# A change to a kernel

A Trainium2 kernel in raw Bass. Each change is traced through the code before it is run; then its result is given, and at the end why.

## The inputs

From the reference program:

~~~python
D_MODEL = 1024
BATCH = 1
SEQ = 128
DEPTH = 2
DEC_BATCH = 1
DEC_SEQ = 256
PAST_LEN = 128
GRID_W = 64
Q_BLOCK = 128
ROPE_BASE = 10000.0
EPS = 1e-6
N_EVEN = (DEPTH + 1) // 2
N_ODD = DEPTH // 2
CONV_CH = D_MODEL // 2
CONV_WIDTH = 31
CONV_PAD = CONV_WIDTH // 2
MLA_HEADS = 8
MLA_NOPE = 64
MLA_ROPE = 32
MLA_QK = MLA_NOPE + MLA_ROPE
MLA_V = 64
MLA_Q_RANK = 384
MLA_KV_RANK = 256
EVEN_IN = 2 * CONV_CH + MLA_Q_RANK + MLA_KV_RANK + MLA_ROPE
EVEN_OUT = CONV_CH + MLA_HEADS * MLA_V
DIFF_HEADS = 8
DIFF_DK = 64
DIFF_DV = 2 * DIFF_DK
DIFF_OUT = DIFF_HEADS * DIFF_DV
N_GROUPS = 4
EXPERTS_PER_GROUP = 8
N_EXPERTS = N_GROUPS * EXPERTS_PER_GROUP
TOP_K_IN_GROUP = 2
EXPERT_FF = 256
kernel_name = "hybrid_diffusion_conv_mla_diffattn_hmoe_step"
~~~

The reference program's inputs, by name, type and shape:

~~~text
x_prompt: float32 [1, 128, 1024]
x_sample: float32 [1, 256, 1024]
cache_mla_ckv: float32 [1, 1, 128, 256]
cache_mla_krope: float32 [1, 1, 128, 32]
cache_diff_k: float32 [1, 1, 128, 8, 2, 64]
cache_diff_v: float32 [1, 1, 128, 8, 128]
c: float32 [1, 1024]
c_ctx: float32 [1024]
ada_w: float32 [2, 1024, 6144]
ada_b: float32 [2, 6144]
norm1_g: float32 [2, 1024]
norm2_g: float32 [2, 1024]
ev_w_in: float32 [1, 1024, 1696]
ev_conv_w: float32 [1, 31, 512]
ev_conv_b: float32 [1, 512]
ev_conv_ln_g: float32 [1, 512]
ev_conv_ln_b: float32 [1, 512]
ev_q_norm_g: float32 [1, 384]
ev_w_qb: float32 [1, 384, 768]
ev_kv_norm_g: float32 [1, 256]
ev_w_kvb: float32 [1, 256, 1024]
ev_qn_g: float32 [1, 96]
ev_kn_g: float32 [1, 96]
ev_w_o: float32 [1, 1024, 1024]
od_w_qkv: float32 [1, 1024, 3072]
od_qn_g: float32 [1, 64]
od_kn_g: float32 [1, 64]
od_lambda_q1: float32 [1, 64]
od_lambda_k1: float32 [1, 64]
od_lambda_q2: float32 [1, 64]
od_lambda_k2: float32 [1, 64]
od_subln_g: float32 [1, 128]
od_w_o: float32 [1, 1024, 1024]
moe_wg: float32 [2, 1024, 4]
moe_bg: float32 [2, 4]
moe_we: float32 [2, 1024, 32]
moe_be: float32 [2, 32]
moe_w_gate: float32 [2, 32, 1024, 256]
moe_w_up: float32 [2, 32, 1024, 256]
moe_w_down: float32 [2, 32, 256, 1024]
~~~

## The kernel

This version passes the check below. Parts that the changes do not touch are left out, as marked.

~~~python
import math
from contextlib import ExitStack
import numpy as np
import concourse.bass as bass
from concourse import mybir
ALU = mybir.AluOpType
ACT = mybir.ActivationFunctionType
AX = mybir.AxisListType
F32 = mybir.dt.float32
U32 = mybir.dt.uint32
I32 = mybir.dt.int32
P = 128
D = 1024
KD = D // P
DEPTH = 2
CTX, LAT = 128, 256
TOK = CTX + LAT
NT = TOK // P
EPS = 1e-6
CH, TAPS = 512, 31
NCH, PADC = CH // P, TAPS // 2
# ... lines 22 to 26 left out
NG, EPG, NE, FF = 4, 8, 32, 256
ROWS = 64
HALF = ROWS // 2
FURTHER = TOK // ROWS
PAIRS = 2 * TOK
FIXED = 2
STATIC = 4
STATIC_TILES = STATIC // 2
GROUPS = 8
IN_GROUP = 3
LAST_GROUP = NE - STATIC - GROUPS * IN_GROUP
TILES = STATIC_TILES + GROUPS + 1
FURTHER_CODE = TILES * P
RING = 6
BUFFERS = 2
PLACES = 4
PAIR_ROUNDS = KD // 2
SLOT = 2048
CONVW = PADC + CTX + PADC + LAT + PADC
# ... lines 46 to 54 left out
M_WORK, M_EQ, M_SEL, M_SEL2, M_ONE1, M_ONE2, M_BOTH, M_PLACE, M_RANK = range(9)
# ... lines 56 to 73 left out
    def add(self, name, reader, own=None):
        self.at[name] = len(self.names)
        if own:
            self.own_sem[name] = own
        self.filled_count.append((self.filled_count[-1] if self.filled_count else 0) + (0 if own else 1))
        self.names.append(name)
        self.reader.append(reader)
        self.read[reader] += 1
        self.count.append(self.read[reader])
KEY_TILES = (1, 2, 0, 3)
def is_large(n):
    return n < STATIC or (n < NE - LAST_GROUP and (n - STATIC) % IN_GROUP == 0)
def tile_of(n):
    return n // 2 if n < STATIC else min(STATIC_TILES + (n - STATIC) // IN_GROUP, TILES - 1)
def first_of_tile(q):
    return 2 * q if q < STATIC_TILES else STATIC + IN_GROUP * (q - STATIC_TILES)
def row_in_tile(n):
    i = n - first_of_tile(tile_of(n))
    if n < STATIC:
# ... lines 93 to 100 stand in the diff
PAIRS_OF_MAPS = HEADS * NT
TURN_LAG, OUT_LAG = 2, 3
# ... lines 103 to 245 left out
def hybrid_trunk(nc, ins, tables, outs):
# ... lines 247 to 252 left out
    sorted_rows = nc.dram_tensor("sorted_rows", (PAIRS + ROWS, D), F32, kind="Internal").ap()
    with ExitStack() as ctx:
# ... lines 255 to 257 left out
        def sem(name):
            if name not in sems:
                sems[name] = ctx.enter_context(nc.semaphore(name))
            return sems[name]
# ... lines 262 to 267 left out
        h_and_rows = sb("h_and_rows", [P, 3 * KD * TOK])
# ... lines 269 to 275 left out
        a7 = sb("a7", [P, 1536 + NCH * CONVW])
# ... lines 277 to 283 left out
        ident = sb("ident", [P, P])
        ones = sb("ones", [P, P])
        below = sb("below", [P, P])
# ... lines 287 to 294 left out
        pTbuf = sb("pTbuf", [P, 4, 3, P])
        small = sb("small", [P, 8, 64])
# ... lines 297 to 307 left out
        head_gains = small[:, 4, 0:2]
        further_code = lam[:, 7:8]
        starts = sb("starts", [P, FURTHER * NE], I32)
# ... lines 311 to 316 stand in the diff
        sgate = a6[0:ROWS, 0:BUFFERS * FF].rearrange("p (b f) -> p b f", b=BUFFERS)
        hid = a6[0:ROWS, BUFFERS * FF:2 * BUFFERS * FF].rearrange("p (b f) -> p b f", b=BUFFERS)
        hidT = a6[:, 2 * BUFFERS * FF:2 * BUFFERS * FF + 2 * BUFFERS * ROWS].rearrange("p (b j r) -> p b j r", b=BUFFERS, j=2)
# ... lines 320 to 323 left out
        htok = xtok
# ... lines 325 to 346 left out
        o_o = a7[:, 0:NT * D].rearrange("p (t n) -> p t n", t=NT)
        maps = a1[:, :].rearrange("p (b m k) -> p b m k", b=4, m=MAPS)
        scaled_router = a4[:, 0:2 * KD * 64].rearrange("p (j c e) -> p j c e", j=2, c=KD)
        zs = a4[:, 1024:1024 + TOK]
        router_bias = a4[:, 1408:1408 + NT * (NG + NE)].rearrange("p (t e) -> p t e", t=NT)
        shift_row = a4[0:2, 1516:1516 + 2 * (NG + NE)].rearrange("p (j e) -> p j e", j=2)
# ... lines 353 to 358 stand in the diff
               for b in (pbuf.rearrange("p b k -> p (b k)"), pTbuf.rearrange("p b j k -> p (b j k)"))]
        y_further = a5[0:ROWS, 3 * D:4 * D]
        spread = a6[:, 2 * BUFFERS * FF + 2 * BUFFERS * ROWS:2 * BUFFERS * FF + 2 * BUFFERS * ROWS + 2 * TOK + BUFFERS * TOK]
        fixedT = spread[:, 0:KD * P].rearrange("p (c r) -> p c r", c=KD)
# ... lines 363 to 365 left out
        pair_codes = a7[:, 4 * TOK:4 * TOK + NE // 2]
        pair_rows = a7[:, 4 * TOK + NE:8 * TOK + NE]
        picks = pair_rows[:, 0:NT * P].rearrange("p (t r) -> p t r", t=NT)
        lane = pair_rows[:, NT * P:NT * P + P]
# ... lines 370 to 381 stand in the diff
        first_further = pTbuf[:, 2, 1:3, :].rearrange("p a b -> p (a b)")[:, 0:FURTHER * NE].rearrange("p (j e) -> p j e", e=NE)
        gsub, gexp, geq, grank, gone, gpen = (rt[:, 9, NT * NG * i:NT * NG * i + NT * NG] for i in range(6))
# ... lines 384 to 406 left out
        def expert_sem(l, n, k):
            return slot_sem(expert_piece(l, n, k)) if n % PLACES < 2 else sem(f"{('third', 'fourth')[n % PLACES - 2]}{k}_landed")
# ... lines 409 to 417 left out
                eng.wait_ge(sem("filled"), groups.filled_count[groups.at[name]])
        def psum(name):
            if name[0] == "final":
                return bank[NT * name[2] + name[1]][:, :]
            return bank[groups.at[name] % 8][:, :]
        def mcol(l, s, c, j):
            return mod[:, l, s, c, j:j + 1]
        def col(i):
# ... lines 426 to 442 left out
        def _(sp):
            def load_piece(i, src, width):
                sp.dma_start(slot(i)[:, 0:width].rearrange("p (k n) -> p k n", k=src.shape[1]), src).then_inc(slot_sem(i), 16)
            def free(i):
                if i >= RING and i - RING in last_reader:
                    is_filled(sp, last_reader[i - RING])
                elif i >= RING:
                    sp.wait_ge(sem("down_filled"), NE - PLACES + 2)
# ... lines 451 to 465 left out
            def expert_loads(l):
                def weights(n, which):
                    e = sp.value_load(slots[0:1, n:n + 1], min_val=0, max_val=NE - 1) if n >= STATIC else n
                    for k in which:
                        w, used = ((e_gate, "gate_up_filled"), (e_up, "gate_up_filled"), (e_down, "down_filled"))[k]
                        into, arrived = expert_slot(l, n, k), expert_sem(l, n, k)
                        if n >= PLACES:
                            sp.wait_ge(sem(used), NE * l + n - PLACES + 1)
                        elif n < 2:
                            free(expert_piece(l, n, k))
                        if k == 2:
                            sp.dma_start(into.rearrange("p (k n) -> p k n", k=2),
                                         w[l, bass.ds(e, 1)].rearrange("e (k p) n -> (e p) k n", p=P)).then_inc(arrived, 16)
                        else:
                            sp.dma_start(into, w[l, bass.ds(e, 1)].rearrange("e (p k) n -> (e p) (k n)", p=P)).then_inc(arrived, 16)
# ... lines 481 to 484 left out
                weights(2, (0, 1, 2))
                weights(3, (0, 1, 2))
# ... lines 487 to 494 stand in the diff
                def loads(j, e, i):
                    first = sp.value_load(starts[0:1, bass.ds(i, 1)], min_val=0, max_val=PAIRS)
                    loaded = sem(f"further{l}_loaded")
                    if not (isinstance(i, int) and i == 0):
                        sp.wait_ge(sem(f"further{l}_added"), PAIR_ROUNDS * i)
                    sp.dma_start(te_further, sorted_rows[bass.ds(first, ROWS), :]).then_inc(loaded, 16)
                    for k, w in enumerate((e_gate, e_up)):
                        sp.dma_start(ring[:, k, :], w[l, bass.ds(e, 1)].rearrange("e (p k) n -> (e p) (k n)", p=P)).then_inc(loaded, 16)
                    sp.dma_start(ring[:, 2, :].rearrange("p (k n) -> p k n", k=2),
                                 e_down[l, bass.ds(e, 1)].rearrange("e (k p) n -> (e p) k n", p=P)).then_inc(loaded, 16)
# ... lines 505 to 555 left out
        def _(pe):
# ... lines 557 to 564 left out
            def product(out, pairs, last=False, ready=None):
                for k, (lhsT, rhs) in enumerate(pairs):
                    if ready:
                        ready(k)
                    mm = pe.matmul(out, lhsT, rhs, start=(k == 0), stop=(k == len(pairs) - 1))
                if last:
                    mm.then_inc(sem("filled"), 1)
# ... lines 572 to 577 left out
                mm.then_inc(sem("filled"), 1)
# ... lines 579 to 599 left out
                mm.then_inc(sem("filled"), 1)
# ... lines 601 to 605 left out
                mm.then_inc(sem("filled"), 1)
# ... lines 607 to 610 left out
                mm.then_inc(sem("filled"), 1)
# ... lines 612 to 624 left out
                mm.then_inc(sem("filled"), 1)
# ... lines 626 to 790 left out
            def routing(l):
# ... lines 792 to 796 left out
                for b in range(2):
# ... lines 798 to 802 left out
                    if b == 0:
# ... lines 804 to 808 left out
                        product(out[0:NE, 0:2], [(rt[:, M_BOTH, NE * t:NE * t + NE], ones[:, 0:2]) for t in range(NT)], True)
                pe.wait_ge(sem("picked"), l + 1)
                is_read(pe, ("htok", l, NT - 1, 1))
                def gather(b):
                    out = opened(("rowsT", l, b))
                    for j in range(4):
                        product(out[:, P * j:P * j + P], [(htok[:, t, 4 * b + j:D:KD], picks[:, t, :]) for t in range(NT)], j == 3)
                gather(0)
# ... lines 817 to 823 stand in the diff
                pe.wait_ge(sem("places_compared"), l + 1)
                for i in range(2):
                    product(out[0:1, NE * i:NE * i + NE], [(expert_values[0:NE, i:i + 1], at_place[0:NE, :])], i == 1)
# ... lines 827 to 837 left out
                mm.then_inc(sem("filled"), 1)
                is_filled(pe, ("first", l))
                pe.nop().then_inc(sem("gate_up_filled"), 1)
            def experts(l):
                work = work_banks(l)
                base = NE * l
                def gate_up(n):
                    w = []
# ... lines 846 to 853 stand in the diff
                        for k in range(2):
                            if is_large(n):
                                mm = pe.matmul(work[1][ROWS * k:ROWS * k + ROWS, 0:FF], rows[:, c, :], w[k][:, c, :],
                                               start=(c == 0), stop=(c == KD - 1), tile_position=(0, ROWS * k))
                            else:
                                for h in range(2):
                                    q = ROWS * k + HALF * h
                                    mm = pe.matmul(work[1][q:q + HALF, 0:P], rows[:, c, 0:HALF], w[k][:, c, P * h:P * h + P],
                                                   start=(c == 0), stop=(c == KD - 1), tile_position=(0, q))
                    mm.then_inc(sem("gate_up_filled"), 1)
                def await_hid(n):
                    pe.wait_ge(sem("hid_ready"), base + n + 1)
                    if base + n:
                        pe.wait_ge(sem("hidT_ready"), base + n)
# ... lines 868 to 871 left out
                def down(n):
                    w = expert_slot(l, n, 2)
                    pe.wait_ge(expert_sem(l, n, 2), expert_landed(l, n, 2))
                    pe.wait_ge(sem("hidT_ready"), base + n + 1)
                    if base + n:
                        pe.wait_ge(sem("y_copied"), base + n)
# ... lines 878 to 889 left out
                def spread_out(q, rounds):
                    q_all = TILES * l + q
                    if rounds and rounds[0] == 0:
                        pe.wait_ge(sem("y_copied"), base + (first_of_tile(q + 1) if q + 1 < TILES else NE))
                        pe.wait_ge(sem("weights_placed"), q_all + 1)
                    for r in rounds:
                        if PAIR_ROUNDS * q_all + r > 1:
                            pe.wait_ge(sem("spread_added"), PAIR_ROUNDS * q_all + r - 1)
                        for i in range(2):
                            mm = pe.matmul(work[4 + 2 * (r % 2) + i][:, 0:TOK], y_pair[q % BUFFERS][:, P * (2 * r + i):P * (2 * r + i + 1)],
                                           weights_at[q % BUFFERS], start=True, stop=True)
                        mm.then_inc(sem("spread_filled"), 1)
                def turn_sorted(tiles):
                    for i in tiles:
                        pe.wait_ge(sem(f"sorted{i}_loaded"), 16 * (l + 1))
                        if i > 1:
                            pe.wait_ge(sem("sorted_by_vector"), PAIRS // P * l + i - 1)
# ... lines 907 to 913 stand in the diff
                        await_hid(n)
                        hid_turn(n)
# ... lines 916 to 924 stand in the diff
                    for i in range(NT):
# ... lines 926 to 945 stand in the diff
                down(NE - 1)
                spread_out(TILES - 1, (0, 1, 2, 3))
                def further_turn(i):
                    pe.wait_ge(sem(f"further{l}_loaded"), 64 * i + 64)
                    for c in range(KD):
                        mm = pe.matmul(work[0][:, ROWS * c:ROWS * c + ROWS], te_further[:, c:D:KD], ident[0:ROWS, 0:ROWS], start=True, stop=True)
                    mm.then_inc(sem(f"further{l}_rows_turned"), 1)
                    pe.wait_ge(sem(f"further{l}_rowsT"), i + 1)
                    for k in range(2):
                        w = ring[:, k, :].rearrange("p (k n) -> p k n", k=KD)
                        for c in range(KD):
                            mm = pe.matmul(work[1 + k][0:ROWS, 0:FF], teT[0][:, c, :], w[:, c, :], start=(c == 0), stop=(c == KD - 1))
# ... lines 958 to 1009 left out
        def _(act):
# ... lines 1011 to 1014 left out
            def done(ins):
                ins.then_inc(sem("read_by_scalar"), 1)
# ... lines 1017 to 1055 left out
            def head_std(l, i, buf, rows, width, view=None):
                act.activation(scratch[:, 0:rows * width], buf, ACT.Square).then_inc(sem("head_squares"), 1)
# ... lines 1058 to 1065 left out
            def diff_attention():
                first = len(attention_units(0))
                for scores, combined, turned, out_of in diff_steps():
                    if scores is not None:
                        n = P if scores % NT == 0 else 3 * P
                        for m in range(MAPS):
                            u = MAPS * scores + m
                            act.wait_ge(sem("negmax_ready"), first + u + 1)
# ... lines 1074 to 1092 left out
                act.activation(small[:, 1, 0:NT * HEADS], small[:, 0, 0:NT * HEADS], ACT.Sqrt, bias=eps[:, 0:1]).then_inc(sem("output_stds"), 1)
            def experts(l):
                work = work_banks(l)
                base = NE * l
                def silu(n):
                    act.wait_ge(sem("gate_up_filled"), base + n + 1)
                    if base + n >= BUFFERS:
                        act.wait_ge(sem("hid_ready"), base + n - 1)
                    gate = psum(("first", l)) if n == 0 else work[1]
                    width = FF if is_large(n) else P
                    act.activation(sgate[:, n % BUFFERS, 0:width], gate[0:ROWS, 0:width], ACT.Silu).then_inc(sem("silu_done"), 1)
                def hid_copy(n):
                    act.wait_ge(sem("hid_turned"), base + n + 1)
                    width = 2 * ROWS if is_large(n) else ROWS
                    act.activation(hidT[:, n % BUFFERS, :, :].rearrange("p j r -> p (j r)")[:, 0:width], work[2][:, 0:width],
                                   ACT.Copy).then_inc(sem("hidT_ready"), 1)
                def y_copy(n):
                    act.wait_ge(sem("down_filled"), base + n + 1)
                    q, row = tile_of(n), row_in_tile(n)
                    earlier = TILES * l + q - 1
                    if earlier > 0:
                        act.wait_ge(sem("spread_filled"), PAIR_ROUNDS * earlier)
                    rows, width = (ROWS, 512) if is_large(n) else (HALF, 256)
                    for b in range(D // width):
                        ins = act.activation(y_pair[q % BUFFERS][row:row + rows, width * b:width * b + width],
                                             work[3][rows * b:rows * b + rows, 0:width], ACT.Copy)
                    ins.then_inc(sem("y_copied"), 1)
                def sorted_copies(tiles):
                    for i in tiles:
                        act.wait_ge(sem("sorted_turned"), 2 * (PAIRS // P * l + i) + 2)
                        act.activation(sortedT[:, 4:8, P * i:P * i + P], work[5 + 2 * (i % 2)].rearrange("p (c r) -> p c r", c=4),
# ... lines 1124 to 1132 stand in the diff
                load_overflow(act, l)
# ... lines 1134 to 1147 stand in the diff
                def further_turn(i):
                    act.wait_ge(sem(f"further{l}_up"), i + 1)
                    act.activation(sgate[:, 0, :], work[1][0:ROWS, 0:FF], ACT.Silu).then_inc(sem(f"further{l}_silu"), 1)
                    act.wait_ge(sem(f"further{l}_hid_turned"), i + 1)
                    act.activation(hidT[:, 0, :, :].rearrange("p j r -> p (j r)"), work[3][:, 0:2 * ROWS],
                                   ACT.Copy).then_inc(sem(f"further{l}_hidT"), 1)
# ... lines 1154 to 1166 left out
            for l in range(DEPTH):
                squares(l, 0)
                modulated(l, 0)
                if l == 0:
# ... lines 1171 to 1195 left out
                    act.activation(small[:, 7, 0:2 * NT], small[:, 6, 0:2 * NT], ACT.Sqrt, bias=eps[:, 0:1]).then_inc(sem("latent_std"), 1)
# ... lines 1197 to 1282 left out
                if l == 0:
                    for j in range(NCH):
                        act.wait_ge(sem("conv_normed"), j + 1)
                        for a, b, src in ((0, CTX, 0), (CTX, TOK, CTX + PADC)):
                            act.activation(hT[:, j, a:b], conv_acc[:, j, src:src + b - a], ACT.Silu, scale=col(C_LNG + j),
                                           bias=col(C_LNB + j)).then_inc(sem("conv_out"), 1)
                squares(l, 1)
                modulated(l, 1)
                for b in range(2):
                    for t in range(NT):
                        is_filled(act, ("htok", l, t, b))
                        done(act.activation(htok[:, t, 512 * b:512 * b + 512], psum(("htok", l, t, b)), ACT.Copy))
                for i, (src, dst, n) in enumerate(((gsub, gexp, NT * NG), (rs[:, R_D, :], rs[:, R_ED, :], NT))):
                    act.wait_ge(sem("exp_asked"), 2 * l + i + 1)
                    act.activation(dst, src, ACT.Exp).then_inc(sem("exp_given"), 1)
                act.wait_ge(sem("cache_stored"), 32 * (l + 1))
                experts(l)
# ... lines 1300 to 1306 left out
        def _(ve):
# ... lines 1308 to 1312 left out
            def link(ins):
                ve.wait_ge(sem("vector_step"), mark(ins))
            def done(ins):
                ins.then_inc(sem("read_by_vector"), 1)
            def over(ap, n):
                return ap.unsqueeze(len(ap.shape)).to_broadcast(tuple(ap.shape) + (n,))
            def scaled(out, a, b, op=ALU.mult):
                return ve.tensor_tensor(out=out, in0=a, in1=b, op=op)
            def ada_columns(l, s):
# ... lines 1322 to 1327 left out
                if s % 3 == 1:
                    is_read(ve, ("adaT", l, s))
                    a = (C_N1 if s == 1 else C_N2) + KD * l
                    ve.scalar_tensor_tensor(out=mod[:, l, s, :, :], in0=mod[:, l, s, :, :], scalar=1.0,
                                            in1=over(cols[:, a:a + KD], 2), op0=ALU.add, op1=ALU.mult).then_inc(sem("scales_ready"), 1)
# ... lines 1333 to 1348 left out
            def scale_router(l):
# ... lines 1350 to 1354 left out
                ve.nop().then_inc(sem("router_scaled"), 1)
# ... lines 1356 to 1359 left out
                ve.nop().then_inc(sem("shift_row_ready"), 1)
# ... lines 1361 to 1381 left out
            def head_norm(i, buf, rows, width, gain, ready):
# ... lines 1383 to 1389 left out
                scaled(buf, buf, gain.unsqueeze(1).to_broadcast((P, rows, width))).then_inc(sem(ready), 1)
# ... lines 1391 to 1404 left out
            def attention(taps):
                units = attention_units(0)
                for scores, turned, outs, sums, columns, conv in attention_steps():
# ... lines 1408 to 1410 left out
                        ve.tensor_reduce(out=negmax[:, u:u + 1], in_=psum(("S", 0, u))[:, 0:n], axis=AX.X, op=ALU.max,
                                         negate=True).then_inc(sem("negmax_ready"), 1)
# ... lines 1413 to 1421 left out
                    if "mean" in conv:
                        assert next(taps, None) is None
                        ve.wait_ge(sem("vector_step"), step[0])
                        ve.nop().then_inc(sem("conv_ready"), 1)
# ... lines 1426 to 1438 left out
            def diff_attention():
                first = len(attention_units(0))
# ... lines 1441 to 1444 left out
                for scores, combined, turned, out_of in diff_steps():
# ... lines 1446 to 1450 left out
                            ve.tensor_reduce(out=negmax[:, u:u + 1], in_=psum(("S", 1, u))[:, 0:n], axis=AX.X, op=ALU.max,
                                             negate=True).then_inc(sem("negmax_ready"), 1)
                    if combined is not None:
# ... lines 1454 to 1459 left out
                        ve.scalar_tensor_tensor(out=maps[:, combined % 4, 0, 0:n], in0=maps[:, combined % 4, 1, 0:n], scalar=rinv[:, u + 1:u + 2],
                                                in1=maps[:, combined % 4, 0, 0:n], op0=ALU.mult, op1=ALU.add).then_inc(sem("maps_combined"), 1)
# ... lines 1462 to 1483 left out
            def routing(l):
# ... lines 1485 to 1490 left out
                def m(i):
                    return rt[:, i, :].rearrange("p (t e) -> p t e", t=NT)
# ... lines 1493 to 1505 left out
                scaled(g(gsub), gl, over(r(R_GMAX), NG), ALU.subtract).then_inc(sem("exp_asked"), 1)
# ... lines 1507 to 1514 left out
                scaled(r(R_D), r(R_M2), r(R_M1), ALU.subtract).then_inc(sem("exp_asked"), 1)
# ... lines 1516 to 1533 left out
                    link(scaled(prefix[:, 1 - a, 16:], prefix[:, a, 16:], prefix[:, a, 16 - d:16 - d + NE], ALU.add))
                    a = 1 - a
# ... lines 1536 to 1542 stand in the diff
                ve.wait_ge(sem("places_ready"), l + 1)
                of_the_choices(m(M_RANK), R_RANK1)
# ... lines 1545 to 1558 left out
                if l:
                    ve.wait_ge(sem("rowsT_ready"), NE)
                count = prefix[:, 1 - a, 16:]
                link(scaled(count, upto, earlier, ALU.subtract))
                is_filled(ve, ("counts", l))
                link(ve.scalar_tensor_tensor(out=key_row, in0=count, scalar=float(NE * ROWS), in1=turn_row[:, :], op0=ALU.mult, op1=ALU.subtract))
# ... lines 1565 to 1570 stand in the diff
                ve.tensor_scalar(outranks[0:NE, :], key_row[0:NE, :], key_col[0:NE, 0:1], None, ALU.is_lt).then_inc(sem("counts_compared"), 1)
                ve.wait_ge(sem("cache_stored"), 32 * (l + 1))
# ... lines 1573 to 1593 left out
                done(ve.tensor_copy(slots[0:1, :], psum(("places", l))[0:1, 0:2 * NE]))
                is_read(ve, ("places", l))
                ve.nop().then_inc(sem("order_ready"), 1)
# ... lines 1597 to 1603 stand in the diff
                of_the_choices(code_base.unsqueeze(1).to_broadcast((P, NT, NE)), R_M1)
                of_the_choices(capacity.unsqueeze(1).to_broadcast((P, NT, NE)), R_M2)
# ... lines 1606 to 1625 left out
                ve.tensor_scalar(pair_codes, turn_row[:, 0:NE:2], row_of[:, 0:1], None, ALU.add).then_inc(sem("pair_codes_ready"), 1)
            def experts(l):
                work = work_banks(l)
                base = NE * l
                def hidden(n):
                    ve.wait_ge(sem("silu_done"), base + n + 1)
                    up = psum(("first", l)) if n == 0 else work[1]
                    width = FF if is_large(n) else P
                    scaled(hid[:, n % BUFFERS, 0:width], sgate[:, n % BUFFERS, 0:width], up[ROWS:2 * ROWS, 0:width]).then_inc(sem("hid_ready"), 1)
                def place_weights(q):
                    count = TILES * l + q
                    if q == 0:
                        ve.wait_ge(sem("pair_rows_ready"), NT * (l + 1))
                        ve.wait_ge(sem("pair_codes_ready"), l + 1)
                    if count:
                        ve.wait_ge(sem("weights_placed"), count)
                    place(weights_at[q % BUFFERS], pair_codes[:, q:q + 1], sem("choices_placed"), count + 1, sem("weights_placed"))
                def place(out, code, half_way, count, ready):
                    ve.scalar_tensor_tensor(out=chosen_by, in0=pair_rows[:, 0:2 * TOK], scalar=code, in1=pair_rows[:, 2 * TOK:4 * TOK],
                                            op0=ALU.is_equal, op1=ALU.mult).then_inc(half_way, 1)
                    ve.wait_ge(half_way, count)
                    scaled(out, chosen_by[:, 0:TOK], chosen_by[:, TOK:2 * TOK], ALU.add).then_inc(ready, 1)
                def add(q, rounds):
                    for r in rounds:
                        ve.wait_ge(sem("spread_filled"), PAIR_ROUNDS * (TILES * l + q) + r + 1)
                        expert_residual(l, r, 4 + 2 * (r % 2)).then_inc(sem("spread_added"), 1)
# ... lines 1652 to 1660 stand in the diff
                load_overflow(ve, l)
                hidden(1)
# ... lines 1663 to 1669 stand in the diff
                def further_turn(i):
                    ve.wait_ge(sem(f"further{l}_rows_turned"), i + 1)
                    ve.tensor_copy(teT[0].rearrange("p c r -> p (c r)"), work[0][:, :]).then_inc(sem(f"further{l}_rowsT"), 1)
                    ve.tensor_scalar(further_code[:, :], further_code[:, :], float(ROWS), None, ALU.add).then_inc(sem(f"further{l}_code"), 1)
# ... lines 1674 to 1677 left out
                    scaled(hid[:, 0, :], sgate[:, 0, :], work[2][0:ROWS, 0:FF]).then_inc(sem(f"further{l}_hid"), 1)
                    ve.wait_ge(sem(f"further{l}_down"), i + 1)
                    ve.tensor_copy(y_further[:, 0:512], work[4][0:ROWS, :])
                    ve.tensor_copy(y_further[:, 512:D], work[5][0:ROWS, :]).then_inc(sem(f"further{l}_y"), 1)
# ... lines 1682 to 1685 left out
                with ve.If(overflows[ve] > 0):
                    ve.wait_ge(sem("spread_added"), PAIR_ROUNDS * TILES * (l + 1))
                    ve.tensor_scalar(further_code[:, :], row_of[:, :], float(FURTHER_CODE - ROWS), None, ALU.add).then_inc(sem(f"further{l}_code"), 1)
# ... lines 1689 to 1700 left out
            link(ve.tensor_copy(turn_row[:, :], iota[:, :]))
            link(ve.tensor_copy(row_of[:, :], row_iota[:, :]))
# ... lines 1703 to 1708 stand in the diff
            link(ve.scalar_tensor_tensor(out=static_lead, in0=row_of[:, :], scalar=100.0, in1=static_lead, op0=ALU.add, op1=ALU.mult))
            link(ve.tensor_scalar(ramp[:, :], turn_row[:, :], -1.0 / ROWS, float(NE), ALU.mult, ALU.add))
# ... lines 1711 to 1713 left out
            for l in range(DEPTH):
# ... lines 1715 to 1717 left out
                if l == 0:
# ... lines 1719 to 1749 left out
                    for t in range(NT):
                        ve.tensor_scalar(proj[:, t, 0:QR], proj[:, t, 0:QR], small[:, 7, 2 * t:2 * t + 1], None,
                                         ALU.mult).then_inc(sem("qa_normed"), 1)
                    for t in range(NT):
                        ve.scalar_tensor_tensor(out=ckv[:, t, :], in0=proj[:, t, QR:QR + KVR], scalar=small[:, 7, 2 * t + 1:2 * t + 2],
                                                in1=bc[:, B_KVN:B_KVN + KVR], op0=ALU.mult, op1=ALU.mult).then_inc(sem("ckv_normed"), 1)
# ... lines 1756 to 1758 left out
                    for t in range(4):
                        src = proj[:, t, QR + KVR:REST] if t < NT else krope_c
                        ve.tensor_copy(k_e[:, t, :, NOPE:], src.unsqueeze(1).to_broadcast((P, HEADS, ROPE))).then_inc(sem("k_rope_placed"), 1)
# ... lines 1762 to 1776 left out
                    def tile_normed(i, x, row, t, gain, given, ready):
# ... lines 1778 to 1781 left out
                        scaled(x[:, :, NOPE:], x[:, :, NOPE:], bc[:, gain + NOPE:gain + QK].unsqueeze(1).to_broadcast((P, HEADS, ROPE))).then_inc(sem(ready), 1)
# ... lines 1783 to 1835 left out
        def _(pool):
            step = [0]
            def link(ins):
                step[0] += 1
                ins.then_inc(sem("pool_step"), 1)
                pool.wait_ge(sem("pool_step"), step[0])
# ... lines 1842 to 1867 left out
            pool.iota(iota[:, :], pattern=[[ROWS, NE]], base=0, channel_multiplier=0).then_inc(sem("constants_ready"), 1)
            def modulated(l, w):
                is_read(pool, ("adaT", l, 3 * w + 1))
                pool.wait_ge(sem("scales_ready"), 2 * l + w + 1)
                for c in range(KD):
                    pool.wait_ge(sem("hn_ready"), KD * l + c + 1)
                    pool.tensor_scalar(hT[:, c, 0:CTX], hn[:, c, 0:CTX], mcol(l, 3 * w + 1, c, 0), mcol(l, 3 * w, c, 0),
                                       ALU.mult, ALU.add).then_inc(sem("h_ctx_ready"), 1)
            for l in range(DEPTH):
                modulated(l, 0)
                if l == 0:
                    link(pool.memset(a7[0:ROWS, 0:D], 0.0))
                    pool.dma_start(sorted_rows[PAIRS:PAIRS + ROWS, :], a7[0:ROWS, 0:D]).then_inc(sem("pad_stored"), 16)
# ... lines 1881 to 1919 left out
                for c in range(HN_BY_VECTOR, KD):
                    pool.tensor_tensor(out=hn[:, c, :], in0=xT[:, c, :], in1=std[:, 0:TOK], op=ALU.mult).then_inc(sem("hn_by_pool"), 1)
                pool.iota(lane.bitcast(I32), pattern=[[1, P]], base=0, channel_multiplier=0).then_inc(sem("lanes_counted"), 1)
                pool.wait_ge(sem("cache_stored"), 32 * (l + 1))
                pool.wait_ge(sem("places_ready"), l + 1)
                for k in range(2):
                    for t in range(NT):
                        is_read(pool, ("htok", l, t, 1))
                        pool.indirect_dma_start(out=sorted_rows, out_offset=bass.IndirectOffsetOnAxis(ap=idx_sorted[:, NT * k + t:NT * k + t + 1], axis=0),
                                                in_=htok[:, t, :], in_offset=None).then_inc(sem("rows_sorted"), 16)
                pool.wait_ge(sem("rows_sorted"), 16 * 2 * NT * (l + 1))
# ... lines 1931 to 1940 stand in the diff
                def rows_copy(n):
                    pool.wait_ge(sem("gate_up_filled"), NE * l + n - 1)
# ... lines 1943 to 1951 stand in the diff
    quarter = rot // 4
    freqs = np.power(np.float32(10000.0), -np.arange(quarter, dtype=np.float32) / np.float32(quarter)).astype(np.float32)
    row = np.repeat(np.arange(LAT // 64, dtype=np.float32), 64)
# ... lines 1955 to 1959 left out
def kernel(**inputs):
# ... lines 1961 to 1968 left out
    for name, a in material.items():
        a = _np.ascontiguousarray(a)
        arrays[f"in_{name}_dram"] = a
        args.append(nc.dram_tensor(f"in_{name}_dram", a.shape, _mybir.dt.from_np(a.dtype), kind="ExternalInput").ap())
# ... lines 1973 to 1977 left out
~~~

## The check

Each version is built for the chip and then run in the instruction-level simulator with its race detector on. The run must end, and the outputs must be finite and agree with the reference within bounds. A version can fail by a data race, a semaphore race, a deadlock, NaN or inf, wrong values, a read of memory that it has not written, or a refusal by the build. The simulator fills memory that was never written with NaN and refuses most reads of bytes that still belong to an earlier tile.

## Change 1, to the kernel above

~~~diff
--- before.py
+++ after.py
@@ -93,8 +93,10 @@
         return ROWS * i
     return (0, ROWS, ROWS + HALF)[i] if n < NE - LAST_GROUP else HALF * i
 def rounds_at(n):
-    i, members = n - first_of_tile(tile_of(n)), 2 if n < STATIC else IN_GROUP if n < NE - LAST_GROUP else LAST_GROUP
-    return ((), (0, 1, 2, 3))[i] if members == 2 else ((), (0, 1), (2, 3), ())[i]
+    if n <= STATIC:
+        return 0, (0, 1, 2, 3) if n == STATIC else ()
+    i, members = n - first_of_tile(tile_of(n)), IN_GROUP if n < NE - LAST_GROUP else LAST_GROUP
+    return tile_of(n) - 1, ((), (0, 1), (2, 3), ())[i]
 def attention_units(l):
     return [(h, t, m) for h in range(HEADS) for t in range(NT) for m in range((1, 2)[l])]
 MAPS = 2
@@ -311,6 +313,7 @@
         slots = small[:, 7, 0:2 * NE].bitcast(I32)
         lead_of_place = small[:, 6, 8:8 + NE]
         row_scaled, is_sorted, static_lead = (small[:, 6, 40 + i:41 + i] for i in range(3))
+        wrapped = small[:, 5, NE:2 * NE]
         iota = starts[:, 0:NE]
         place_iota = starts[:, NE:NE + NE - STATIC]
         overflow = sb("overflow", [P, DEPTH], I32)
@@ -353,6 +356,7 @@
         sortedT = h_and_rows[:, 0:KD * (PAIRS + ROWS)].rearrange("p (c r) -> p c r", c=KD)
         sorted_in = [h_and_rows[:, KD * (PAIRS + ROWS) + D * i:KD * (PAIRS + ROWS) + D * i + D] for i in range(2)]
         sorted_in.append(a7[:, 4 * TOK + NE + 4 * P:4 * TOK + NE + 4 * P + D])
+        sorted_in.extend(htok[:, t, :] for t in range(NT))
         te_further = a4[0:ROWS, 0:D]
         y_pair = [b[:, 0:D] for b in (pbuf.rearrange("p b k -> p (b k)"), pTbuf.rearrange("p b j k -> p (b j k)"))]
         teT = [b[:, D:D + KD * ROWS].rearrange("p (c r) -> p c r", c=KD)
@@ -370,12 +374,14 @@
         xout = a2[:, 0:3072].rearrange("p (t d) -> p t d", t=NT)
         conv_sq = a6[:, 0:NCH * CONVO].rearrange("p (c t) -> p c t", c=NCH)
         before = pTbuf[:, 0, 0, 0:NT * NE].rearrange("p (t e) -> p t e", t=NT)
+        begins = pTbuf[:, 0, 1, 0:NE]
         key_row = pTbuf[:, 1, 0, 0:NE]
         outranks = pTbuf[:, 1, 0, NE:2 * NE]
         at_place = pTbuf[:, 1, 0, 2 * NE:3 * NE]
         key_col, lead_col = pTbuf[:, 1, 1, 0:1], pTbuf[:, 1, 1, 2:3]
         count_col = pTbuf[:, 1, 1, 4:6]
         expert_values = pTbuf[:, 1, 1, 8:10]
+        fixed_counts = pTbuf[:, 1, 1, 12:14]
         past_large, past_second, past_third = (pTbuf[:, 1, 2, NE * i:NE * i + NE] for i in range(3))
         code_base, capacity = pTbuf[:, 2, 0, 0:NE], pTbuf[:, 2, 0, NE:2 * NE]
         after_base = pTbuf[:, 2, 0, 2 * NE:3 * NE]
@@ -487,8 +493,13 @@
                 weights(0, (2,))
                 weights(1, (0, 1, 2))
                 sp.wait_ge(sem("order_ready"), l + 1)
-                weights(STATIC, (0, 1))
-                for n in range(STATIC + 1, NE):
+                for n in (PLACES, PLACES + 1):
+                    weights(n, (0, 1))
+                for n in (PLACES, PLACES + 1):
+                    weights(n, (2,))
+                weights(PLACES + 2, (0, 1, 2))
+                weights(PLACES + 3, (0, 1))
+                for n in range(PLACES + 4, NE):
                     weights(n, (0, 1))
                     weights(n - 1, (2,))
                 weights(NE - 1, (2,))
@@ -817,7 +828,7 @@
                 out = opened(("lead", l))
                 pe.wait_ge(sem("counts_compared"), l + 1)
                 product(out[0:NE, 0:2], [(outranks[0:NE, :], ones[0:NE, 0:2])])
-                product(out[0:NE, 2:4], [(below[0:NE, 0:NE], count_col[0:NE, :])])
+                product(out[0:NE, 2:4], [(below[0:NE, 0:NE], count_col[0:NE, :]), (ones[0:FIXED, 0:NE], fixed_counts[0:FIXED, :])])
                 product(out[:, NE:2 * NE], [(ones[0:NE, :], outranks[0:NE, :])], True)
                 gather(1)
                 out = opened(("places", l))
@@ -846,8 +857,15 @@
                     for k in range(2):
                         pe.wait_ge(expert_sem(l, n, k), expert_landed(l, n, k))
                         w.append(expert_slot(l, n, k).rearrange("p (k n) -> p k n", k=KD))
-                    rows = fixedT[:, :, ROWS * n:ROWS * n + ROWS] if n < FIXED else teT[n % BUFFERS]
-                    if n >= FIXED:
+                    if n < FIXED:
+                        rows = fixedT[:, :, ROWS * n:ROWS * n + ROWS]
+                    elif n == FIXED:
+                        rows = sortedT[:, :, 0:ROWS]
+                        pe.wait_ge(sem("sorted_by_vector"), PAIRS // P * l + 1)
+                        pe.wait_ge(sem("sorted_by_scalar"), PAIRS // P * l + 1)
+                        pe.wait_ge(sem("hid_ready"), base + n)
+                    else:
+                        rows = teT[n % BUFFERS]
                         pe.wait_ge(sem("rowsT_ready"), base + n + 1)
                         pe.wait_ge(sem("hid_ready"), base + n)
                     for c in range(KD):
@@ -907,7 +925,7 @@
                             pe.wait_ge(sem("sorted_by_scalar"), PAIRS // P * l + i - 1)
                         for b in range(2):
                             for c in range(4):
-                                mm = pe.transpose(work[4 + 2 * (i % 2) + b][:, P * c:P * c + P], sorted_in[i % 3][:, 4 * b + c:D:KD], ident[:, :])
+                                mm = pe.transpose(work[4 + 2 * (i % 2) + b][:, P * c:P * c + P], sorted_in[i][:, 4 * b + c:D:KD], ident[:, :])
                             mm.then_inc(sem("sorted_turned"), 1)
                 def fixed_and_turns():
                     def finish(n):
@@ -916,9 +934,12 @@
                         down(n)
                     gate_up(1)
                     finish(0)
-                    turn_sorted((0, 1, 2))
+                    turn_sorted((0,))
                     finish(1)
-                    turn_sorted((3, 4, 5))
+                    gate_up(FIXED)
+                    turn_sorted((1, 2, 3, 4, 5))
+                    finish(FIXED)
+                def codes():
                     pe.wait_ge(sem("sorted_by_vector"), PAIRS // P * (l + 1))
                     pe.wait_ge(sem("sorted_by_scalar"), PAIRS // P * (l + 1))
                     pe.wait_ge(sem("diagonals_ready"), l + 1)
@@ -926,20 +947,21 @@
                         mm = pe.matmul(work[4 + i], ones[:, :], diagonals[:, 4 * i:4 * i + 4, :], start=True, stop=True)
                         mm.then_inc(sem("codes_filled"), 1)
                 def step(n):
-                    if n > FIXED:
-                        await_hid(n - 1)
+                    if n == FIXED + 1:
+                        gate_up(n)
+                        codes()
+                        return
+                    await_hid(n - 1)
                     gate_up(n)
-                    if n == FIXED:
-                        return
                     hid_turn(n - 1)
-                    spread_out(tile_of(n) - 1, rounds_at(n))
+                    spread_out(*rounds_at(n))
                     down(n - 1)
                 load_overflow(pe, l)
                 assert groups.names[at[0] - 1] == ("first", l) and (at[0] - 1 - EXPERT_BANKS_FROM[l]) % 8 != 1
                 for name in groups.names[at[0] - 8:at[0] - 1]:
                     is_read(pe, name)
                 fixed_and_turns()
-                for n in range(FIXED, NE):
+                for n in range(FIXED + 1, NE):
                     step(n)
                 await_hid(NE - 1)
                 hid_turn(NE - 1)
@@ -1124,9 +1146,8 @@
                                        ACT.Copy).then_inc(sem("sorted_by_scalar"), 1)
                 def step(n):
                     silu(n)
-                    if n > FIXED:
-                        hid_copy(n - 1)
-                        y_copy(n - 1)
+                    hid_copy(n - 1)
+                    y_copy(n - 1)
                 is_filled(act, ("rowsT", l, 1))
                 done(act.activation(fixedT[:, 4:8, :], psum(("rowsT", l, 1)).rearrange("p (c r) -> p c r", c=4), ACT.Copy))
                 silu(0)
@@ -1134,14 +1155,19 @@
                 silu(1)
                 hid_copy(0)
                 y_copy(0)
-                sorted_copies((0, 1, 2))
+                sorted_copies((0,))
                 hid_copy(1)
                 y_copy(1)
-                sorted_copies((3, 4, 5))
+                silu(FIXED)
+                sorted_copies((1, 2, 3, 4, 5))
+                hid_copy(FIXED)
+                act.wait_ge(sem("pair_codes_ready"), l + 1)
+                y_copy(FIXED)
+                silu(FIXED + 1)
                 for i in range(NT):
                     act.wait_ge(sem("codes_filled"), NT * l + i + 1)
                     act.activation(pair_rows[:, 512 * i:512 * i + 512], work[4 + i], ACT.Copy).then_inc(sem("pair_rows_ready"), 1)
-                for n in range(FIXED, NE):
+                for n in range(FIXED + 2, NE):
                     step(n)
                 hid_copy(NE - 1)
                 y_copy(NE - 1)
@@ -1536,7 +1562,9 @@
                 earlier, upto = prefix[:, a, 15:15 + NE], prefix[:, a, 16:]
                 link(scaled(m(M_RANK), pr[:, 0:NE * NT].rearrange("p (t e) -> p t e", t=NT), before, ALU.add))
                 done(ve.nop())
-                link(scaled(m(M_PLACE), m(M_RANK), earlier.unsqueeze(1).to_broadcast((P, NT, NE)), ALU.add))
+                link(ve.scalar_tensor_tensor(out=begins, in0=earlier, scalar=earlier[:, FIXED:FIXED + 1], in1=wrapped,
+                                             op0=ALU.subtract, op1=ALU.add))
+                link(scaled(m(M_PLACE), m(M_RANK), begins.unsqueeze(1).to_broadcast((P, NT, NE)), ALU.add))
                 of_the_choices(m(M_PLACE), R_P1)
                 ins = ve.tensor_copy(idx_sorted[:, :], rs[:, R_P1:R_P2 + 1, :].rearrange("p k t -> p (k t)"))
                 ins.then_inc(sem("places_ready"), 1)
@@ -1565,6 +1593,7 @@
                 col = psum(("counts", l))
                 link(ve.scalar_tensor_tensor(out=key_col[0:NE, :], in0=col[0:NE, 0:1], scalar=float(NE * ROWS), in1=row_scaled[0:NE, :],
                                              op0=ALU.mult, op1=ALU.subtract))
+                link(ve.tensor_scalar(fixed_counts[0:FIXED, :], col[0:FIXED, 0:2], -1.0, None, ALU.mult))
                 done(ve.tensor_copy(count_col[0:NE, :], col[0:NE, 0:2]))
                 link(ve.memset(key_col[0:STATIC, :], -1e6))
                 is_read(ve, ("counts", l))
@@ -1597,7 +1626,7 @@
                 link(scaled(after_base, count, capacity, ALU.subtract))
                 link(ve.tensor_reduce(out=rs[:, R_TURN, 0:1], in_=after_base, axis=AX.X, op=ALU.max))
                 link(ve.tensor_scalar(overflow[:, l:l + 1], rs[:, R_TURN, 0:1], 0.0, None, ALU.is_gt))
-                link(scaled(after_base, earlier, capacity, ALU.add))
+                link(scaled(after_base, begins, capacity, ALU.add))
                 link(scaled(first_further, after_base.unsqueeze(1).to_broadcast((P, FURTHER, NE)), over(turn_row[:, 0:FURTHER], NE), ALU.add))
                 link(ve.tensor_scalar(starts[:, :].rearrange("p (j e) -> p j e", e=NE), first_further, float(PAIRS), None, ALU.min))
                 ve.nop().then_inc(sem("starts_ready"), 1)
@@ -1652,9 +1681,9 @@
                 def step(n):
                     hidden(n)
                     q = tile_of(n)
-                    if n == first_of_tile(q):
+                    if n == first_of_tile(q) or n == FIXED + 1:
                         place_weights(q - 1)
-                    add(q - 1, rounds_at(n))
+                    add(*rounds_at(n))
                 hidden(0)
                 ve.wait_ge(sem("hid_ready"), base + 1)
                 done(ve.nop())
@@ -1663,7 +1692,9 @@
                 for i in range(PAIRS // P):
                     ve.wait_ge(sem("sorted_turned"), 2 * (PAIRS // P * l + i) + 1)
                     ve.tensor_copy(sortedT[:, 0:4, P * i:P * i + P], work[4 + 2 * (i % 2)].rearrange("p (c r) -> p c r", c=4)).then_inc(sem("sorted_by_vector"), 1)
-                for n in range(FIXED, NE):
+                    if i == 0:
+                        hidden(FIXED)
+                for n in range(FIXED + 1, NE):
                     step(n)
                 place_weights(TILES - 1)
                 add(TILES - 1, (0, 1, 2, 3))
@@ -1703,6 +1734,8 @@
             link(ve.tensor_copy(lead_of_place[:, STATIC:], place_iota[:, :]))
             for i in range(STATIC):
                 link(ve.memset(lead_of_place[:, i:i + 1], 100.0 + i))
+            link(ve.memset(wrapped, 0.0))
+            link(ve.memset(wrapped[:, 0:FIXED], float(PAIRS)))
             link(ve.tensor_scalar(row_scaled, row_of[:, :], float(ROWS), None, ALU.mult))
             link(ve.tensor_scalar(is_sorted, row_of[:, :], float(STATIC), None, ALU.is_ge))
             link(ve.tensor_scalar(static_lead, is_sorted, -1.0, 1.0, ALU.mult, ALU.add))
@@ -1931,10 +1964,9 @@
                 for i in range(3):
                     pool.dma_start(sorted_in[i], sorted_rows[P * i:P * i + P, :]).then_inc(sem(f"sorted{i}_loaded"), 16)
                 is_filled(pool, ("rowsT", l, 1))
+                for i in range(3, PAIRS // P):
+                    pool.dma_start(sorted_in[i], sorted_rows[P * i:P * i + P, :]).then_inc(sem(f"sorted{i}_loaded"), 16)
                 link(pool.memset(sortedT[:, :, PAIRS:], 0.0))
-                for i in range(3, PAIRS // P):
-                    pool.wait_ge(sem("sorted_turned"), 2 * (PAIRS // P * l + i - 3) + 2)
-                    pool.dma_start(sorted_in[i - 3], sorted_rows[P * i:P * i + P, :]).then_inc(sem(f"sorted{i}_loaded"), 16)
                 pool.wait_ge(sem("starts_ready"), l + 1)
                 pool.wait_ge(sem("sorted_by_vector"), PAIRS // P * (l + 1))
                 pool.wait_ge(sem("sorted_by_scalar"), PAIRS // P * (l + 1))
@@ -1943,9 +1975,9 @@
                     first = pool.value_load(slots[0:1, NE + n:NE + n + 1], min_val=0, max_val=PAIRS)
                     rows = ROWS if is_large(n) else HALF
                     pool.tensor_copy(teT[n % BUFFERS][:, :, 0:rows], sortedT[:, :, bass.ds(first, rows)]).then_inc(sem("rowsT_ready"), 1)
-                pool.nop().then_inc(sem("rowsT_ready"), FIXED)
+                pool.nop().then_inc(sem("rowsT_ready"), FIXED + 1)
                 pool.wait_ge(sem("order_ready"), l + 1)
-                for n in range(FIXED, NE):
+                for n in range(FIXED + 1, NE):
                     rows_copy(n)
             pool.wait_ge(sem("cache_stored"), 64)
 def rope_tables(rot):
~~~

### Trace

1. Hunks in order.
 - `rounds_at` returns a tile and rounds.
 - `wrapped` is `small[:, 5, 32:64]`.
 - `sorted_in` grows from 3 to 6 buffers, the new three being `htok[:, t, :]`.
 - `begins` and `fixed_counts` are new views in `pTbuf`.
 - The SP weight order for experts 4 to 7 changes.
 - The `lead` product gets a second pair.
 - `gate_up(2)` reads `sortedT[:, :, 0:64]`.
 - `turn_sorted` indexes `sorted_in[i]`.
 - The PE schedule moves expert 2 forward and splits out `codes()`.
 - The scalar order follows, with a wait on `pair_codes_ready`.
 - Vector routing computes `begins`, `fixed_counts` and `after_base`.
 - Vector steps place tile 0 at n = 3, and `hidden(2)` moves into the sorted loop.
 - `wrapped` is set up.
 - Pool issues all six loads without `sorted_turned` waits.
 - `rowsT_ready` starts at 3 and `rows_copy` at n = 3.

2. Sorted order. `earlier` is `prefix[15:47]` beside `upto` at 16, so it is an exclusive sum and `earlier[2]` = c0+c1. `begins` gives expert 2 place 0, expert 3 place c2, expert 0 place 768-c0-c1 and expert 1 place 768-c1. That is a bijection on 0..767. The scalar operand is a [P,1] SBUF column starting on the same partition as the inputs. `begins` is linked before `M_PLACE` reads it.

3. Does the matmul side agree? `below` times `count_col` plus ones times `fixed_counts` (-c0, -c1) gives earlier minus (c0+c1). Experts 0 and 1 become negative, -(c0+c1) and -c1. Their slots NE+0 and NE+1 are read by no printed line: Pool's `value_load` now starts at n = 3, and SP reads slots n of 4 and above. Integers this small are exact in fp32.

4. PSUM of that product: `out[0:NE, 2:4]` is written with start on k = 0, then k = 1 adds. The Trainium skill's PSUM page says a start matmul clears the bank's bits in its quadrants and later non-start ones add where bits are set. The first write has just set columns 2:4, and nothing comes between. Columns 0:2 are closed already, and their data stays. `fixed_counts[0:FIXED]` is linked on the vector engine before `counts_compared`, for which PE waits.

5. `wrapped`: memset to 0, then 768 in columns 0:2, both linked at the start. Whether an omitted line writes `small[:, 5, 32:64]` is not printed; no printed line does.

6. `pTbuf` offsets: `begins` 128..159, `fixed_counts` 524..525, both inside `y_pair[1]` (0..1023). Could the earlier `y_copy(2)`, which writes `y_pair[1]`, overwrite routing values still in use, such as `code_base` at 768? `act.wait_ge(sem("pair_codes_ready"), l + 1)` precedes it, and that increment is on the last routing vector instruction shown. `outranks`, `at_place` and `expert_values` are read by PE before `places` is filled, which the vector engine consumes before `order_ready`. Ordered.

7. `diagonals` has 12*128 = 1536 columns and its location is left out. `y_copy(2)` can now run before `codes()`. If it lay in `pTbuf` it would need all 1536 columns, including `teT[1]` at 1024..1535. In the passing kernel `rows_copy(3)` writes that after only two gate_ups and the sorted copies, with nothing ordering it behind the code matmuls. So it does not lie there.

8. `htok` as load target. Readers before: the scatter DMAs, with `rows_sorted` waited at the full 96 per layer, and the PE gathers. `gather(1)` ends in `rowsT` b = 1, and `is_filled(pool, ("rowsT", l, 1))` stands before the new loads; `gather(0)` is earlier on PE. Each `htok[:, t, :]` is [128, 1024], as the transposes need. Layer 1's scalar writes to `htok` come after `sorted_turned` waits that cover the transposes. Other aliases of `xtok` are not printed; `y_further` at `a5[.., 3D:]` is one neighbour, and no printed line writes `htok` during experts.

9. The removed `sorted_turned` waits guarded reuse of buffers 0..2. With `sorted_in[i]` over six buffers there is no reuse within a layer. `sorted_in[2]` (a7 2080..3103) overlaps `pair_rows` (1568..3103), but scalar writes those after `codes_filled`, which follows all transposes on PE.

10. `gate_up(2)`: waits `sorted_by_vector` and `sorted_by_scalar` at 6l+1, meaning tile 0 in both chunk halves, columns 0:128. It reads 0:64. `hid_ready` base+2 frees bank `work[1]` from `hidden(1)`, which itself followed `silu(1)`.

11. Cycle hunt, first part. PE: gate_up(1), finish(0), turn 0, finish(1), gate_up(2), turns 1..5, finish(2). Scalar: silu(1), copies 0, sorted 0, copies 1, silu(2), sorted 1..5, hid_copy(2), y_copy(2), silu(3). Vector: hidden(1), sorted 0, hidden(2), sorted 1..5, step 3. `turn_sorted` for i = 3 needs vector count 6l+2, after hidden(2), which needs silu(2), which needs gate_up(2), already issued. Does finish(1) need anything from turn 1? `down(1)` needs hidT base+2 and y_copied base+1, both served. No cycle here.

12. Step 3: `gate_up(3)` needs rowsT_ready base+4: Pool's nop gives 3, `rows_copy(3)` the fourth, after six sorted copies and gate_up_filled base+2. Total 3+29 = 32 per layer. Then `codes()` uses banks 4..6 after all sorted copies. Scalar: silu(3), then pair rows. Vector: hidden(3), then `place_weights(0)` waits on pair rows.

13. Step 4: PE does gate_up(4), hid_turn(3), spread of tile 0, down(3). Round 2 waits `spread_added`; vector step 4 runs hidden(4) (silu(4) only needs gate_up(4)), `place_weights(1)` into the other buffer, then add(0). Both engines take (0, four rounds) from `rounds_at(4)`. Step 5 gives (1,(0,1)), step 6 (1,(2,3)); n = 31 gives (9, ()) and the last tile is added after. `y_copy(4)` reuses `y_pair[0]` after `spread_filled` 4*(11l+1), i.e. tile 0 read.

14. SP: weights 4 and 5 gate/up need gate_ups 0 and 1; their downs need downs 0 and 1, done before gate_up(2). Expert 6 needs gate_up(2) and down(2); 7 needs gate_up(3); 8 needs gate_up(4), whose weights are already issued; then 7's down needs down(3). Each piece is issued once: downs 4, 5, 6, then 7..30 in the loop, then 31.

15. Buffers `hid[0]`, `sgate[0]`, `hidT[0]` for expert 2: silu(2) waits hid_ready base+1, hidden(2) follows silu(2), which follows hid_copy(0); hid_copy(2) follows hid_turn(2), after down(0) on PE. PE matmuls complete in order per the skill's TensorE page. `teT[1]` at n = 3 had no earlier reader this layer, and `first_further` (896..1151) is consumed before `starts_ready`, for which Pool waits.

16. Overflow: `after_base` uses `begins`, matching sorted places; it is clamped to 768, and 64 pad rows follow. Consistent.

17. No fault follows from the printed lines. The riskiest new access is the load into `htok`, closed by `is_filled(pool, ("rowsT", l, 1))`; next is the early write of `y_pair[1]`, closed by the `pair_codes_ready` wait. The residual risk is hidden aliases of `small[:, 5]`, `pTbuf[:, 0, 1]` and `xtok`. The forecast is that the version passes.

Verdict before the run: it passes the check (chance of passing: 84 in 100).

### Result

The version failed with a data race.

~~~text
RaceCondition: Single-core race (core 0)
WRITE(h_and_rows) without proper synchronization with prior op WRITE(h_and_rows) that updates sorted3_loaded to 16, but this WRITE only waited on sorted3_loaded >= 0. The prior op is SDMA packets on SWDGE queue 0 (qPoolDynamic) engines 0,1,2,3,4,5,6,7,8,9,10,11,12,13,14,15 (#31 on engine 0).
Prior Instruction I-12290 :  PL DMACopy wait:S[filled]>=188 out=[dt.float32@h_and_rows_set+3072:[[9216, 128], [1, 1024]]] in=[dt.float32@sorted_rows_set+393216:[[1024, 128], [1, 1024]]] queue=qPoolDynamic mode=Copy oob_is_err=True cce_op=AluOpType.bypass single_packet=False ant_dge_precooked=False  update:S[sorted3_loaded]+=16
Current Instruction I-12293 :  PL Memset out=[dt.float32@h_and_rows_set+768:[[9216, 128], [832, 8], [1, 64]]] mode=Const constant=0  update:S[pool_step]++1
~~~

## Trying a fix

The message names two unordered Pool writes to `h_and_rows`: the `sorted3_loaded` DMA fills columns 3072..4095, while the memset of `sortedT[:, :, PAIRS:]` writes 64 columns at 768 + 832c. Its c = 3 block, 3264..3327, lies inside. Thus `htok[:, 0, :]`, added by `sorted_in.extend`, starts at 3072. With three contiguous tiles, `htok` likely fills 3072..6143, all inside `sortedT`, 0..6655. Delaying the DMAs past the memset would not suffice: copies of tile 0 would overwrite input tiles 3 to 5 before their transposes. A repair can supply input storage outside `sortedT`. The three old buffers do, at 6656..7679, 7680..8703 and in `a7`; `h_and_rows` has only 512 columns beyond them. Reuse therefore needs `i % 3` and each DMA's wait for transpose i - 3.

~~~diff
--- before.py
+++ after.py
@@ -357,5 +357,4 @@
         sorted_in = [h_and_rows[:, KD * (PAIRS + ROWS) + D * i:KD * (PAIRS + ROWS) + D * i + D] for i in range(2)]
         sorted_in.append(a7[:, 4 * TOK + NE + 4 * P:4 * TOK + NE + 4 * P + D])
-        sorted_in.extend(htok[:, t, :] for t in range(NT))
         te_further = a4[0:ROWS, 0:D]
         y_pair = [b[:, 0:D] for b in (pbuf.rearrange("p b k -> p (b k)"), pTbuf.rearrange("p b j k -> p (b j k)"))]
@@ -926,5 +925,5 @@
                         for b in range(2):
                             for c in range(4):
-                                mm = pe.transpose(work[4 + 2 * (i % 2) + b][:, P * c:P * c + P], sorted_in[i][:, 4 * b + c:D:KD], ident[:, :])
+                                mm = pe.transpose(work[4 + 2 * (i % 2) + b][:, P * c:P * c + P], sorted_in[i % 3][:, 4 * b + c:D:KD], ident[:, :])
                             mm.then_inc(sem("sorted_turned"), 1)
                 def fixed_and_turns():
@@ -1965,7 +1964,8 @@
                     pool.dma_start(sorted_in[i], sorted_rows[P * i:P * i + P, :]).then_inc(sem(f"sorted{i}_loaded"), 16)
                 is_filled(pool, ("rowsT", l, 1))
+                link(pool.memset(sortedT[:, :, PAIRS:], 0.0))
                 for i in range(3, PAIRS // P):
-                    pool.dma_start(sorted_in[i], sorted_rows[P * i:P * i + P, :]).then_inc(sem(f"sorted{i}_loaded"), 16)
-                link(pool.memset(sortedT[:, :, PAIRS:], 0.0))
+                    pool.wait_ge(sem("sorted_turned"), 2 * (PAIRS // P * l + i - 3) + 2)
+                    pool.dma_start(sorted_in[i - 3], sorted_rows[P * i:P * i + P, :]).then_inc(sem(f"sorted{i}_loaded"), 16)
                 pool.wait_ge(sem("starts_ready"), l + 1)
                 pool.wait_ge(sem("sorted_by_vector"), PAIRS // P * (l + 1))
~~~

All six loads now avoid `sortedT`, and each reused buffer waits for both transpose groups of its previous tile. The restored waits make no cycle: turn 0 precedes `finish(1)`, turns 1 and 2 follow `gate_up(FIXED)`, which needs only tile 0, and tiles 3 to 5 follow them. The early expert 2 and the new order remain. The remaining risk is a fault that the race hid, chiefly an alias of `wrapped` or `begins`, or the early write to `y_pair[1]`. Chance of passing: 83 in 100.

The patched version passed the check.

The run confirms that the race is gone and shows no second fault; it was not run on a chip. The patch cures the fault: loads 3 to 5 go to buffers outside `sortedT`, each after the transposes of tile i - 3. It gives up the six-buffer loading without `sorted_turned` waits, and keeps the early `gate_up(FIXED)` and the new sorted order. The place of `htok` was inferred from the message, with the later tiles marked likely.

## Why change 1 failed

Where two views of one backing tensor overlap they are the same bytes, and another name gives no order between their writers. The Trainium skill's DMA page names the completion semaphore as the ordering that an author has, so issuing the loads before the memset on Pool orders nothing.

Before the change, loads 3 to 5 reused buffers outside `sortedT`, each after a `sorted_turned` wait, and `htok` was dead once `rows_sorted` had reached its full count and `rowsT` b = 1 was filled.

The results on a chip would be wrong too: load 3 (3072..4095) and the scalar engine's copy of tile 0 into `sortedT` (3328..3455 at c = 4) share bytes, so whichever lands later destroys the other's rows before they are used.

The trace in hindsight. Step 8 went wrong. It left `xtok` open, then said "no printed line writes `htok` during experts", treating a different name as different bytes. The memset and both engines' sorted copies write there, through `sortedT`.

The passing code pointed to it. `is_filled(pool, ("rowsT", l, 1))` stood directly before the memset, after three loads that needed no such wait. `rowsT` reads `htok` and `picks`; `picks` is in `a7`, so the wait points to `htok` in `h_and_rows`. There, `sortedT` and two buffers fill 8704 of 9216 columns. The 512 left cannot hold the 3072 columns of `htok`, so it had to overlap them.

Step 9 called six names "no reuse within a layer", which fails for the same reason. Step 17 took the `rowsT` wait as closing the new load; it orders only the gather's reads, not the later memset or copies. The patched version takes back the reuse that step 9 saw removed, with its waits.

Two smaller slips change nothing: step 8 names `y_further` a neighbour, but it lies in `a5` while `htok` lies in `h_and_rows`; step 15 ends `first_further` at 1151, but its slice of 6 × 32 = 192 columns ends at 1087.

To carry over. When a change makes any engine or DMA write into a dead buffer, find its byte range and compare it with every view of the same backing tensor; a guard before a write to another view can be evidence that the two overlap.
